# A change to a kernel

A Trainium2 kernel in Tile. Each change is traced through the code before it is run; then its result is given, and at the end why.

## The inputs

From the reference program:

~~~python
D_MODEL = 1024
BATCH = 1
SEQ = 512
DEPTH = 2
N_MEM = 256
RMS_EPS = 1e-6
N_SUBNORMS = 6
ML_HEADS = 4
ML_QK_DIM = D_MODEL // 2 // ML_HEADS
ML_V_DIM = D_MODEL // ML_HEADS
ML_CHUNK = 64
ML_GATE_CAP = 15.0
ML_IN_WIDTH = 2 * ML_HEADS * ML_QK_DIM + 2 * D_MODEL + 2 * ML_HEADS
SB_HEADS = 16
SB_HEAD_DIM = D_MODEL // SB_HEADS
SB_BLOCK = 128
XA_HEADS = 4
XA_HEAD_DIM = D_MODEL // XA_HEADS
D_FF = -(-8 * D_MODEL // (3 * 256)) * 256
N_ML_LAYERS = (DEPTH + 1) // 2
N_SB_LAYERS = DEPTH // 2
DEPTH_2 = 1
N_META = 16
HGRN_HEAD_V = 128
HGRN_WIDTH = D_MODEL // 2
HGRN_HEADS = HGRN_WIDTH // HGRN_HEAD_V
HGRN_EXPAND = 128
HGRN_KDIM = HGRN_HEADS * HGRN_EXPAND
CHUNK = 64
POOL_WINDOWS = (2, 4, 8, 16)
POOL_GROUPS = len(POOL_WINDOWS)
POOL_WIDTH = D_MODEL // 2
POOL_GROUP_DIM = POOL_WIDTH // POOL_GROUPS
D_FF_2 = 2816
CONV_WIDTH = 3
EPS = 1e-6
LOG_FLOOR = 1e-30
SPLITS = (HGRN_KDIM, HGRN_KDIM, HGRN_WIDTH, HGRN_WIDTH, POOL_WIDTH, D_MODEL, D_MODEL)
def setup_inputs(seed=0):
    out = dict(first_inputs(seed))
    for name, value in second_inputs(seed + 1).items():
        if name != "x":
            out[name + "_2"] = value
    return out
def setup_inputs(seed=0):
    import zlib
    import numpy as np
    out = dict(_drawn_inputs(seed))
    spreads = {}
    factors = {'ml_head_gain': 2.762,
     'meta_tokens_2': 2.862,
     'mix_norm_post_2': 3.044,
     'hgrn_out_norm_2': 5.481,
     'pool_scale_2': 4.024,
     'ffn_norm_post_2': 3.34,
     'ffn_conv_b_2': 8.0}
    for name, (base, spread) in spreads.items():
        noise = np.random.default_rng([zlib.crc32(name.encode()), seed]).standard_normal(out[name].shape)
        drawn = base * np.exp(spread * noise) if base else spread * noise
        out[name] = __import__('jax').numpy.asarray(drawn.astype(out[name].dtype))
    for name, factor in factors.items():
        out[name] = (out[name] * factor).astype(out[name].dtype)
    return out
~~~

## The kernel

This version passes the check below. Parts that the changes do not touch are left out, as marked.

~~~python
from collections import deque
from contextlib import ExitStack
import concourse.bass as bass
import concourse.tile as tile
from concourse import mybir
from concourse.masks import make_identity
from concourse._compat import with_exitstack
dt = mybir.dt
F32 = dt.float32
F32R = dt.float32r
BF16 = dt.bfloat16
U32 = dt.uint32
AF = mybir.ActivationFunctionType
ALU = mybir.AluOpType
AX = mybir.AxisListType
PSUM = bass.MemoryType.PSUM
P = 128
D = 1024
KC = D // P
S = 512
NM = 16
T = NM + S
EPS = 1e-6
FF = 2816
FC = FF // P
PH = ((0, 2), (2, 4), (4, 7), (7, 11))
HA = (16, 272)
HB = (272, 528)
SLOT = 1056
TABLES = {
# ... lines 31 to 38 left out
    def __init__(self, k, cls):
        self.k, self.cls = k, cls
    def free(self):
        self.k.free_slots[self.cls].append(self.i)
class K:
    def __init__(self, ctx, tc, I, out, dbg=None):
# ... lines 45 to 47 left out
        self.V, self.A, self.G, self.E = nc.vector, nc.scalar, nc.gpsimd, nc.tensor
        self.cp = ctx.enter_context(tc.tile_pool(name="cp", bufs=1))
        self.sp = ctx.enter_context(tc.tile_pool(name="sp", bufs=1))
        self.np_ = ctx.enter_context(tc.tile_pool(name="np", bufs=2))
        self.pp = ctx.enter_context(tc.tile_pool(name="pp", bufs=1, space=PSUM))
# ... lines 53 to 56 left out
        self.xT = self.cp.tile([P, KC, T], F32, tag="xT", name="xT")
        self.HN = self.cp.tile([P, KC, 2, T], F32R, tag="HN", name="HN")
# ... lines 59 to 61 left out
    def nm(self, s):
        self.cnt += 1
        return f"{s}_{self.cnt}"
    def new_ot(self, p, dtype=F32R):
        t = self.cp.tile([P, 2, 2, T], dtype, tag=f"OT{p}", name=self.nm("OT"))
        self.OT[2 * p], self.OT[2 * p + 1] = t[:, 0], t[:, 1]
        return t
    def partition(self, w, a):
        self.free_slots["W"] = deque(f"w{i}" for i in range(w))
        self.free_slots["A"] = deque(f"w{i}" for i in range(w, w + a))
        self.nw = w
    def weights(self, n):
        d = n - self.nw
        a, b = ("A", "W") if d > 0 else ("W", "A")
        for _ in range(abs(d)):
            self.free_slots[b].append(self.free_slots[a].popleft())
        self.nw = n
    def S(self, dtype=F32, cls="A", name="s"):
        s = Slot(self, cls)
        s.i = self.free_slots[cls].popleft()
        if isinstance(s.i, str):
            s.t = self.sp.tile([P, SLOT], dtype, tag=s.i, name=self.nm(name))
        else:
            s.t = s.i
            assert dtype == F32
        return s
    def set_banks(self, mm, at, o=0):
        self.banks["mm"] = deque(range(mm))
        self.banks["at"] = deque(range(mm, mm + at))
        self.banks["o"] = deque(range(mm + at, mm + at + o))
        self.banks["st"] = deque([7])
        assert mm + at + o <= 7
    def B(self, cls="mm"):
        i = self.banks[cls].popleft()
        self.banks[cls].append(i)
        return self.pp.tile([P, 512], F32, tag=f"b{i}", name=self.nm("ps"))
    def tmp(self, tag, shape, dtype=F32, bufs=2):
        return self.np_.tile([P] + list(shape), dtype, tag=tag, name=self.nm(tag), bufs=bufs)
    def dbg(self, name, ap):
        if name in self.dbg_out:
            self.nc.sync.dma_start(self.dbg_out[name], ap)
    def act(self, out, in_, func, **kw):
        st = TABLES.get(func)
        if st is not None and st != self.table:
            p = self.A.preload_act_table_set(st).ins
            for i in self.table_users:
                self.after(p, i)
            self.table, self.table_load, self.table_users = st, p, []
        r = self.A.activation(out, in_, func, **kw)
        if st is not None:
            self.after(r.ins, self.table_load)
            self.table_users.append(r.ins)
        return r
    def after(self, ins, prev):
        self.tc.add_manual_dep(
            ins,
            prev.name,
            mybir.DependencyInfo(mybir.DependencyClass.NoSync, mybir.DependencyReason.DATA),
            reason="table order",
        )
    def later(self, a, v):
        for i, prev in ((a, self.last_a), (v, self.last_v)):
            if i is not None:
                self.after(i, prev)
    def mm3(self, ps, l, r, start, stop):
        (lh, ll), (rh, rl) = l, r
        mm = self.E.matmul
        mm(ps, lh, rh, start=start, stop=False)
        mm(ps, lh, rl, start=False, stop=False)
        mm(ps, ll, rh, start=False, stop=stop)
    def loadw(self, src, k0, nk, c0, ncol, late=False):
        raw = self.S(F32, "W", "wr")
        hi = self.S(F32R, "W", "wh")
        lo = self.S(F32R, "W", "wl")
        n = nk * ncol
        v = lambda s: s.t[:, :n].rearrange("p (k c) -> p k c", k=nk)
        self.nc.sync.dma_start(v(raw), src[k0 * P : (k0 + nk) * P, c0 : c0 + ncol].rearrange("(k p) c -> p k c", p=P))
        ins = self.split(raw.t[:, :n], hi.t[:, :n], lo.t[:, :n])
        if late:
            self.later(*ins)
        raw.free()
        return [(k0 + i, v(hi)[:, i], v(lo)[:, i]) for i in range(nk)], [hi, lo]
    def wpair(self, src, c0, ncol=256, kr=(0, KC), late=False):
        per = max(1, 1024 // ncol)
        nk = kr[1] - kr[0]
        parts = -(-nk // per)
        step = -(-nk // parts)
        ks, slots = [], []
        for k0 in range(kr[0], kr[1], step):
            a, b = self.loadw(src, k0, min(step, kr[1] - k0), c0, ncol, late)
            ks += a
            slots += b
        return [(h, l) for _, h, l in ks], slots
    def lin(self, w, j, act, rng, evac, ncol=P):
        ps = self.B()[:, : rng[1] - rng[0]]
        n = len(w)
        for k in range(n):
            h, l = w[k]
            c = slice(j * P, j * P + P)
            a = act(k)
            self.mm3(ps, (h[:, c], l[:, c]), (a[0][:, rng[0] : rng[1]], a[1][:, rng[0] : rng[1]]), k == 0, k == n - 1)
        evac(ps)
    def lins(self, jobs, act, rng):
        ps = [self.B()[:, : rng[1] - rng[0]] for _ in jobs]
        n = len(jobs[0][0])
        for k in range(n):
            a = act(k)
            r = a[0][:, rng[0] : rng[1]], a[1][:, rng[0] : rng[1]]
            for p, (w, j, _) in zip(ps, jobs):
                c = slice(j * P, j * P + P)
                self.mm3(p, (w[k][0][:, c], w[k][1][:, c]), r, k == 0, k == n - 1)
        for p, (_, _, evac) in zip(ps, jobs):
            evac(p)
    def linN(self, w, act, t0, tn, evac):
        ncol = w[0][0].shape[-1]
        ps = self.B()[:tn, :ncol]
        n = len(w)
        for k in range(n):
            a = act(k)
            self.mm3(ps, (a[0][:, t0 : t0 + tn], a[1][:, t0 : t0 + tn]), w[k], k == 0, k == n - 1)
        evac(ps)
    def split(self, src, hi, lo, gain=None):
        return self.A.copy(hi, src).ins, self.V.tensor_sub(lo, src, hi.bitcast(F32)).ins
    def rstd(self, ss, n, dim, out, r2=None):
        n1 = lambda: self.tmp("n1", [272], bufs=5)[:, :n]
        V = self.V
        l, v = n1(), n1()
        if r2 is None:
            self.act(l, ss, AF.Ln, scale=1.0 / dim, bias=self.eps[:, 0:1])
            V.tensor_scalar(v, ss, 1.0 / dim, EPS, op0=ALU.mult, op1=ALU.add)
        else:
            V.scalar_tensor_tensor(v, ss, 1.0 / dim, r2, op0=ALU.mult, op1=ALU.mult)
            self.act(l, v, AF.Ln, bias=self.eps[:, 0:1])
            V.tensor_scalar_add(v, v, EPS)
        self.act(out, l, AF.Exp, scale=-0.5)
        t = n1()
        V.tensor_mul(t, out, out)
        V.scalar_tensor_tensor(t, t, -0.5, v, op0=ALU.mult, op1=ALU.mult)
        V.scalar_tensor_tensor(out, t, 1.5, out, op0=ALU.add, op1=ALU.mult)
    def new_rb(self):
        self.RB = self.tmp("rb", [T], bufs=2)
    def gsplit(self, c, rng, g):
        t0, t1 = rng
        x = self.xT[:, c, t0:t1]
        hi = self.HN[:, c, 0, t0:t1]
        self.A.mul(hi, x, g(c))
        self.V.scalar_tensor_tensor(self.HN[:, c, 1, t0:t1], x, g(c), hi.bitcast(F32), op0=ALU.mult, op1=ALU.subtract)
# ... lines 209 to 224 left out
    def rcols(self, t0s):
        rc = self.tmp("rc", [8], bufs=2)
        for i, (t0, tn) in enumerate(t0s):
            ps = self.B("st")
            self.E.transpose(ps[:tn, :P], self.RB[:, t0 : t0 + tn], self.ident)
            self.V.tensor_copy(rc[:tn, i : i + 1], ps[:tn, 0:1])
        return rc
    def postnorm(self, rng, y, yacc, rpre, after, step):
        t0, t1 = rng
        n = t1 - t0
        V = self.V
# ... lines 236 to 257 left out
    def hn(self, k):
        return self.HN[:, k, 0], self.HN[:, k, 1]
    def ot(self, k):
        return self.OT[k][:, 0], self.OT[k][:, 1]
    def outproj(self, ws, act, gpost, after, rngs, nf=1, pre=None, yprev=None, ext=None, fill=None):
# ... lines 263 to 322 left out
    def consts(self):
        V, A, G, nc = self.V, self.A, self.G, self.nc
        c = lambda name, shape, d=F32: self.cp.tile(shape, d, tag=name, name=name)
        self.ident = c("ident", [P, P])
        make_identity(nc, self.ident)
        self.ones = c("ones", [P, P])
        V.memset(self.ones, 1.0)
        self.eps = c("eps", [P, 1])
        V.memset(self.eps, EPS)
        gn = c("gn", [P, 256])
        I = self.I
# ... lines 334 to 349 left out
        def turn(i):
            st, rows, n, c0 = todo[i]
            r0 = 0
            for a in rows:
                (nc.sync if i else nc.scalar).dma_start(st[r0 : r0 + a.shape[0]], a)
                r0 += a.shape[0]
            ps = self.B("mm")
            self.E.transpose(ps[:, :n], st[:n], self.ident[:n, :n])
            self.last_a = A.copy(gn[:, c0 : c0 + n], ps[:, :n]).ins
        self.turn_gains, self.gr = turn, gr
        turn(0)
# ... lines 361 to 367 left out
    def masks(self):
        G, V = self.G, self.V
        c = lambda name, shape, d=F32: self.cp.tile(shape, d, tag=name, name=name)
# ... lines 371 to 384 left out
        G.iota(self.cnt_i, pattern=[[1, NM]], base=1, channel_multiplier=0)
    def more_consts(self):
        V, A = self.V, self.A
        c = lambda name, shape, d=F32: self.cp.tile(shape, d, tag=name, name=name)
# ... lines 389 to 394 left out
        self.mk_b, self.id_b, self.zb = (c(n, [P, P], BF16) for n in ("mk_b", "id_b", "zb"))
        self.later(A.copy(self.mk_b, s.t[:, 7 * P : 8 * P]).ins, None)
        self.later(A.copy(self.id_b, self.ident).ins, None)
        V.memset(self.zb, 0.0)
        s.free()
# ... lines 400 to 415 left out
    def fetch_x(self, hf):
        out = []
        for ti in (2 * hf, 2 * hf + 1):
            s = self.S(F32, "A", "xl")
            self.nc.sync.dma_start(s.t[:, :D], self.I["x"][0, ti * P : ti * P + P, :])
            out.append(s)
        return out
    def turn_x(self, hf, sl):
        g = self.g_norm(0, 0)
        t0 = NM + hf * 256
        for c in range(0, KC, 2):
            ps = self.B("mm" if c % 4 else "at")
            for j in range(2):
                for i in range(2):
                    self.E.transpose(ps[:, j * 256 + i * P :][:, :P], sl[i].t[:, (c + j) * P : (c + j + 1) * P], self.ident)
            for j in range(2):
                x = ps[:, j * 256 : j * 256 + 256]
# ... lines 433 to 436 left out
                ).ins
            cp = self.V.tensor_copy if c % 4 else self.A.copy
            cp(self.xT[:, c : c + 2, t0 : t0 + 256], ps.rearrange("p (c t) -> p c t", c=2))
        for s in sl:
            s.free()
    def memn(self):
        raw = []
        for m in range(2):
            s = self.S(F32, "A", "mem")
            self.nc.sync.dma_start(s.t[:, :D], self.I["mem"][0, m * P : m * P + P, :])
            j = self.S(F32, "A", "memj")
            ss = self.tmp("st1", [8], bufs=4)
            self.act(j.t[:, :D], s.t[:, :D], AF.Square, accum_out=ss[:, 0:1])
            j.free()
            self.act(ss[:, 1:2], ss[:, 0:1], AF.Ln, scale=1.0 / D, bias=self.eps[:, 0:1])
            self.act(ss[:, 2:3], ss[:, 1:2], AF.Exp, scale=-0.5)
            self.V.tensor_scalar(ss[:, 3:4], ss[:, 0:1], 1.0 / D, EPS, op0=ALU.mult, op1=ALU.add)
            self.V.tensor_mul(ss[:, 4:5], ss[:, 2:3], ss[:, 2:3])
            self.V.scalar_tensor_tensor(ss[:, 4:5], ss[:, 4:5], -0.5, ss[:, 3:4], op0=ALU.mult, op1=ALU.mult)
            self.V.scalar_tensor_tensor(ss[:, 5:6], ss[:, 4:5], 1.5, ss[:, 2:3], op0=ALU.add, op1=ALU.mult)
            self.V.tensor_scalar_mul(s.t[:, :D], s.t[:, :D], ss[:, 5:6])
            raw.append(s)
        out = []
        for c in range(0, KC, 2):
            o = self.S(F32R, "A", "memT")
            ps = self.B("mm")
            for i in range(2):
                for m in range(2):
                    self.E.transpose(ps[:, i * 256 + m * P : i * 256 + m * P + P], raw[m].t[:, (c + i) * P : (c + i + 1) * P], self.ident)
            ov = o.t[:, :1024].rearrange("p (c h t) -> p c h t", c=2, h=2)
            for i in range(2):
# ... lines 468 to 474 left out
    def kv(self, layer):
        mt, w0 = self.memn(), self.wpair(self.I["xa_w_kv"][layer], 0)
        yield
        W = self.I["xa_w_kv"][layer]
# ... lines 479 to 481 left out
        for p in range(4):
            w, sl = self.wpair(W, p * 256) if p else w0
            for j in range(2):
                self.lin(w, j, act, (0, 256), lambda ps: self.A.copy(part(0, p)[:, j * 256 : j * 256 + 256], ps))
            for s in sl:
                s.free()
            yield
        for p in range(4):
            w, sl = self.wpair(W, D + p * 256)
            for m in range(2):
                self.linN(w, act, m * P, P, lambda ps: self.A.copy(part(1, p)[:, m * 256 : m * 256 + 256], ps))
            for s in sl:
                s.free()
# ... lines 495 to 498 left out
    def xattn(self, layer):
        V, A, E = self.V, self.A, self.E
        W = self.I["xa_w_q"][layer]
        qs = {}
        def part(n, i):
            return self.OT[n].rearrange("p h t -> p (h t)")[:, i * 512 : i * 512 + 512].rearrange("p (h t) -> p h t", h=2)
        def kv_split(h):
            for i in range(2):
                d = self.OT[2 * h + i].rearrange("p h t -> p (h t)")[:, :1024].rearrange("p (i h t) -> p i h t", i=2, h=2)
                src = self.kv_part(i, h).rearrange("p (i t) -> p i t", i=2)
                self.split(src, d[:, :, 0], d[:, :, 1])
# ... lines 510 to 513 left out
        def q_evac(h, j):
            hi, lo = (s.t[:, j * 512 : j * 512 + 512] for s in qs[h])
            return lambda ps: self.split(ps, hi, lo)
        def att(h):
            qh, ql = (s.t[:, :1024].rearrange("p (c t) -> p c t", c=2) for s in qs[h])
            pT = [self.B("at") for _ in range(2)]
            for tp in range(2):
                ps = self.B("at")
                for i in range(2):
                    ts_ = slice((tp * 2 + i) * P, (tp * 2 + i) * P + P)
                    for c in range(2):
                        k = part(2 * h, c)
                        self.mm3(ps[:, i * 256 : i * 256 + 256], (qh[:, c, ts_], ql[:, c, ts_]), (k[:, 0], k[:, 1]), c == 0, c == 1)
                st = self.tmp("st1", [8], bufs=4)
                V.tensor_reduce(st[:, 0:2], ps.rearrange("p (i m) -> p i m", i=2), axis=AX.X, op=ALU.max)
                V.tensor_mul(st[:, 2:4], st[:, 0:2], rs[:, 4 + 2 * tp : 6 + 2 * tp])
                e = self.tmp("t", [528], bufs=4)[:, :512].rearrange("p (i m) -> p i m", i=2)
                for i in range(2):
                    r = rs[:, 2 * tp + i : 2 * tp + i + 1]
                    self.act(e[:, i], ps[:, i * 256 : i * 256 + 256], AF.Exp, scale=r, bias=st[:, 2 + i : 3 + i], accum_out=st[:, 4 + i : 5 + i])
                V.reciprocal(st[:, 6:8], st[:, 4:6])
                for i in range(2):
                    ti = tp * 2 + i
                    V.tensor_scalar_mul(e[:, i], e[:, i], st[:, 6 + i : 7 + i])
                    for m in range(2):
                        E.transpose(pT[m][:, ti * P : ti * P + P], e[:, i, m * P : m * P + P], self.ident)
            pts = [self.S(F32R, "A", "pT") for _ in range(2)]
            ph, pl = (s.t[:, :1024].rearrange("p (m t) -> p m t", m=2) for s in pts)
            for m in range(2):
                self.split(pT[m], ph[:, m], pl[:, m])
            for c in range(2):
                o = self.B("at")
                cs = slice(c * P, c * P + P)
                for m in range(2):
                    v = part(2 * h + 1, m)
                    self.mm3(o, (v[:, 0, cs], v[:, 1, cs]), (ph[:, m], pl[:, m]), m == 0, m == 1)
                n = 2 * h + c
                self.split(o, self.OT[n][:, 0, NM:T], self.OT[n][:, 1, NM:T])
            for s in (*pts, *qs[h]):
                s.free()
# ... lines 554 to 567 left out
    def ffn(self, gu, Wd, first, actf, gpost, after, rngs, down_rngs=None, pre=None, nf=1, nlead=2, ext=None):
# ... lines 569 to 571 left out
        def gu_pair(p):
            w = gu(p, 256)
            for rng in one(rngs):
                for j in range(2):
                    n = 2 * p + j
                    actf(w, n, j, rng, *hid(n))
            for x in w:
                for s in x[1]:
                    s.free()
# ... lines 581 to 589 left out
        if after is None:
# ... lines 591 to 593 left out
            for c0 in (0, 4):
                ps = self.B("mm")
                for c in range(4):
                    g = gpost(c0 + c).to_broadcast([P, P])
                    self.E.matmul(ps[:, c * P : c * P + P], g, self.ident, start=True, stop=True)
                self.A.copy(gb.t[:, c0 * P : c0 * P + 512], ps)
        def down_nat(ph):
            V, A = self.V, self.A
# ... lines 602 to 608 left out
            for q in range(2):
                w, sl = self.wpair(Wd, q * 512, 512, kr=(k0, k1))
                cs = slice(q * 512, q * 512 + 512)
                for ti in range(4):
                    d = ys[ti].t[:, cs]
                    def evac(ps):
                        if ph == 0:
                            A.copy(d, ps)
                            return
                        V.tensor_add(d, d, ps)
                        if last:
                            sq = self.tmp("t", [528], bufs=4)[:, :512]
                            self.act(sq, d, AF.Square, accum_out=sts[ti][:, q : q + 1])
                            if q == 0:
                                V.tensor_mul(d, d, gb.t[:, cs])
# ... lines 624 to 643 left out
        def down(ph):
# ... lines 645 to 651 left out
            for p in range(4):
                w, sl = ws(p * 256)
                for j in range(2):
                    for rng in one(down_rngs):
                        d = ys[p].t.rearrange("p (c t) -> p c t", c=2)[:, j, rng[0] : rng[1]]
                        if ph == 0:
                            self.lin(w, j, act, rng, lambda ps: self.A.copy(d, ps))
                        else:
                            self.lin(w, j, act, rng, lambda ps: self.V.tensor_add(d, d, ps))
# ... lines 661 to 670 left out
    def swiglu_gu(self, layer):
        W = self.I["ffn_w_gate_up"][layer]
        return lambda p, nc_: [self.wpair(W, p * nc_, nc_), self.wpair(W, FF + p * nc_, nc_)]
    def swiglu(self, w, n, j, rng, hi, lo):
        t0, t1 = rng
        sg = self.tmp("t", [528], bufs=4)[:, : t1 - t0]
        h = self.tmp("t", [528], bufs=4)[:, : t1 - t0]
        def gate(ps):
            self.V.tensor_mul(sg, ps, self.RB[:, t0:t1])
            self.act(sg, sg, AF.Silu)
        self.lin(w[0][0], j, self.hn, rng, gate)
        def up(ps):
            self.V.tensor_mul(h, sg, ps)
            self.split(h, hi[:, t0:t1], lo[:, t0:t1])
        self.lin(w[1][0], j, self.hn, rng, up)
    def mlstm(self):
        nc, V, A, E = self.nc, self.V, self.A, self.E
        I = self.I
        W = I["ml_w_in"][0]
        c = lambda name, shape, d=F32: self.cp.tile(shape, d, tag=name, name=name)
        x0 = self.fetch_x(0)
        x1 = self.fetch_x(1)
        self.consts()
        self.turn_x(0, x0)
        wo0 = self.wpair(W, 2048, late=True)
        self.masks()
        self.turn_x(1, x1)
        self.new_rb()
        self.xstat(HA)
        self.xstat(HB)
        self.set_banks(3, 4)
        def proj(h):
            qk = self.S(F32, "A", "qk")
            v = self.S(F32, "A", "v")
            rngs = ((NM, T),)
            wq, s1 = self.wpair(W, h * P, ncol=P)
            wk, s2 = self.wpair(W, 512 + h * P, ncol=P)
            wv, s3 = self.wpair(W, 1024 + h * 256)
            for ri, rng in enumerate(rngs):
                d = slice(rng[0] - NM, rng[1] - NM)
                self.lin(wq, 0, self.hn, rng, lambda ps: V.tensor_mul(qk.t[:, d], ps, self.RB[:, rng[0] : rng[1]]))
                self.lin(wk, 0, self.hn, rng, lambda ps: V.scalar_tensor_tensor(
                    qk.t[:, 512 + rng[0] - NM : 512 + rng[1] - NM], ps, float(P) ** -0.5, self.RB[:, rng[0] : rng[1]], op0=ALU.mult, op1=ALU.mult))
                for ti in range((rng[0] - NM) // P, (rng[1] - NM) // P):
                    self.linN(wv, self.hn, NM + ti * P, P, lambda ps: A.mul(v.t[:, ti * 256 : ti * 256 + 256], ps, rc[:, ti : ti + 1]))
            for s in s1 + s2 + s3:
                s.free()
            return qk, v
        def att(h, qk, v, og):
            q, k = qk.t[:, :512], qk.t[:, 512:1024]
            sel = self.ident[0:4, h : h + 1].to_broadcast([4, P])
            Mb = self.B("at")
            E.matmul(Mb, sel, M, start=True, stop=True)
            pt = [self.S(F32, "A", "P") for _ in range(2)]
            Ps = [pt[i // 2].t[:, (i % 2) * 512 : (i % 2) * 512 + 512 - i * P] for i in range(4)]
            for si in range(4):
                n0 = si * P
                w = 512 - n0
                sps = self.B("at")
                E.matmul(sps[:, :w], k[:, n0 : n0 + P], q[:, n0:], start=True, stop=True)
                dd = self.tmp("t", [528], bufs=4)
                V.scalar_tensor_tensor(dd[:, :P], Mb[:, n0 : n0 + P], acol[:, si, h : h + 1], mask, op0=ALU.subtract, op1=ALU.max)
                self.act(dd[:, :P], dd[:, :P], AF.Exp, scale=-1.0)
                if w > P:
                    self.act(dd[:, P:w], Mb[:, n0 + P :], AF.Exp, scale=-1.0, bias=acol[:, si, h : h + 1])
                V.tensor_mul(Ps[si], dd[:, :w], sps[:, :w])
            den = self.B("at")
            for si in range(4):
                E.matmul(den[:, si * P :], self.ones, Ps[si], start=si == 0, stop=si == 3)
            eb = self.B("at")
            E.matmul(eb, sel, em, start=True, stop=True)
            num = [self.B("at") for _ in range(2)]
            for c in range(2):
                for si in range(4):
                    E.matmul(num[c][:, si * P :], v.t[:, si * 256 + c * P : si * 256 + c * P + P], Ps[si], start=si == 0, stop=si == 3)
            da = self.tmp("t", [528], bufs=4)[:, :512]
            self.act(da, den, AF.Abs)
            V.tensor_max(da, da, eb)
            V.reciprocal(da, da)
            hv = qk.t[:, :1024].rearrange("p (c t) -> p c t", c=2)
            for c in range(2):
                V.tensor_mul(hv[:, c], da, num[c])
            sq = pt[0].t[:, :1024].rearrange("p (c t) -> p c t", c=2)
            self.act(sq, hv, AF.Square)
            for hf in range(2):
                ts_ = slice(hf * 256, hf * 256 + 256)
                ss = self.B("at")[:, :256]
                for c in range(2):
                    E.matmul(ss, self.ones, sq[:, c, ts_], start=c == 0, stop=c == 1)
                r = self.tmp("n1", [272], bufs=5)[:, :256]
                self.rstd(ss, 256, 256, r)
                for c in range(2):
                    n = 2 * h + c
                    V.scalar_tensor_tensor(hv[:, c, ts_], hv[:, c, ts_], self.g_head(n), r, op0=ALU.mult, op1=ALU.mult)
            ogv = og.t[:, :1024].rearrange("p (c t) -> p c t", c=2)
            V.tensor_mul(hv, hv, ogv)
            for c in range(2):
                self.split(hv[:, c], self.OT[2 * h + c][:, 0, NM:T], self.OT[2 * h + c][:, 1, NM:T])
            for s in (qk, v, og, *pt):
                s.free()
        ogs = []
        def og_job(wo, j, rng):
            d = ogs[-1].t[:, j * 512 + rng[0] - NM : j * 512 + rng[1] - NM]
            def oe(ps):
                V.tensor_mul(d, ps, self.RB[:, rng[0] : rng[1]])
                self.act(d, d, AF.Sigmoid)
            return wo, j, oe
        for h in range(4):
            ogs.append(self.S(F32, "A", "og"))
            (wo, s4) = self.wpair(W, 2048 + h * 256) if h else wo0
            for rng in (HA, HB) if h == 0 else ((NM, T),):
                if h == 0:
                    self.lins([og_job(wo, j, rng) for j in range(2)], self.hn, rng)
                else:
                    for j in range(2):
                        self.lin(wo, j, self.hn, rng, og_job(wo, j, rng)[2])
            for s in s4:
                s.free()
            if h == 0:
                mask = c("mlmask", [P, P])
                V.memset(mask, 0.0)
                self.G.affine_select(out=mask, in_=mask, pattern=[[1, P]], compare_op=ALU.is_ge, fill=1e4, base=0, channel_multiplier=-1)
                wg = self.S(F32, "A", "wg")
                wgv = wg.t[:, : KC * 64].rearrange("p (k c) -> p k c", k=KC)
                V.memset(wg.t[:, : KC * 64], 0.0)
                for i in range(2):
                    nc.scalar.dma_start(wgv[:, :, 32 * i : 32 * i + 4], W[:, 3072 + 4 * i : 3076 + 4 * i].rearrange("(k p) c -> p k c", p=P))
                bg = self.tmp("st1", [8], bufs=4)
                V.memset(bg, 0.0)
                for i in range(2):
                    nc.scalar.dma_start(bg[32 * i : 32 * i + 4, 0:1], I["ml_b_gate"][0, 4 * i : 4 * i + 4].rearrange("(p o) -> p o", o=1))
# ... lines 802 to 807 left out
                    o = ps[:64, rng[0] - NM : rng[1] - NM]
                    for k in range(KC):
                        a = self.hn(k)
                        self.mm3(o, (wgsv[:, 0, k], wgsv[:, 1, k]), (a[0][:, rng[0] : rng[1]], a[1][:, rng[0] : rng[1]]), k == 0, k == KC - 1)
                wg.free()
                wgs.free()
                gs = self.S(F32, "A", "gs")
                g2 = self.S(F32, "A", "g2")
                th, tmp = gs.t[:64, :512], gs.t[:64, 512:1024]
                V.tensor_mul(th, ps[:64], self.RB[:64, NM:T])
                self.act(th, th, AF.Tanh, scale=1.0 / 15, bias=bg[:64, 1:2])
        self.load_meta()
        self.more_consts()
        self.act(tmp[32:36], th[32:36], AF.Abs)
        self.act(tmp[32:36], tmp[32:36], AF.Exp, scale=-15.0)
        u, l = g2.t[:64, :512], g2.t[:64, 512:1024]
        V.tensor_scalar_add(u[32:36], tmp[32:36], 1.0)
        self.act(l[32:36], u[32:36], AF.Ln)
        V.scalar_tensor_tensor(u[32:36], u[32:36], -1.0, tmp[32:36], op0=ALU.add, op1=ALU.subtract)
        V.tensor_sub(l[32:36], l[32:36], u[32:36])
        V.tensor_scalar(tmp[32:36], th[32:36], 15.0, 0.0, op0=ALU.mult, op1=ALU.min)
        V.tensor_sub(l[32:36], tmp[32:36], l[32:36])
        gsb = self.S(F32, "A", "gsb")
        gsc = self.S(F32, "A", "gsc")
        lf, Bc = gsb.t[0:4, :512], gsb.t[0:4, 512:1024]
        M, em = gsc.t[0:4, :512], gsc.t[0:4, 512:1024]
        A.copy(lf, l[32:36])
        z = self.tmp("t", [528], bufs=4)[:, :512]
        V.memset(z[0:4], 0.0)
        V.tensor_tensor_scan(Bc, lf, z[0:4], 0.0, op0=ALU.add, op1=ALU.add)
        V.scalar_tensor_tensor(lf, th[0:4], 15.0, Bc, op0=ALU.mult, op1=ALU.subtract)
        V.tensor_tensor_scan(M, lf, z[0:4], 0.0, op0=ALU.max, op1=ALU.max)
        V.tensor_add(em, M, Bc)
        self.act(em, em, AF.Exp, scale=-1.0)
        acol = c("acol", [P, 4, 4])
        ps = self.B("at")
        for ti in range(4):
            E.transpose(ps[:, ti * 4 : ti * 4 + 4], lf[:, ti * P : ti * P + P], self.ident[:4, :4])
        V.tensor_copy(acol.rearrange("p a b -> p (a b)"), ps[:, :16])
        gs.free()
        g2.free()
        gsb.free()
        self.dbg("a", lf)
        self.dbg("M", M)
        rc = self.rcols([(NM + i * P, P) for i in range(4)])
        prev = None
        for h in range(4):
            cur = (*proj(h), ogs[h])
            if prev:
                att(h - 1, *prev)
            prev = cur
        att(3, *prev)
        gsc.free()
    def sb(self, first):
        nc, V, A, E, G = self.nc, self.V, self.A, self.E, self.G
        W = self.I["sb_w_qkv"][0]
        mk_b, id_b, zb = self.mk_b, self.id_b, self.zb
        vp = {}
        qk = {}
        def proj_v(g, w, rng):
            if g not in vp:
                vp[g] = [self.S(F32, "A", "v") for _ in range(2)]
                for s in vp[g]:
                    G.memset(s.t[:, :768].rearrange("p (a x) -> p a x", x=192)[:, :, 64:128], 0.0)
            for ti in range((rng[0] - NM) // P, (rng[1] - NM) // P):
                dst = vp[g][ti // 2].t[:, (ti % 2) * 384 : (ti % 2) * 384 + 384].rearrange("p (a x y) -> p a x y", a=2, y=64)[:, :, 0::2, :]
                self.linN(w, self.hn, NM + ti * P, P, lambda ps: A.mul(dst, ps.rearrange("p (a x y) -> p a x y", a=2, y=64), rc[:, ti : ti + 1]))
        def qk_parts(p):
            return qk[p].t[:, :1024], self.OT[p].rearrange("p h t -> p (h t)")[:, :1024]
        def qk_jobs(p, wq, wk, j, rng):
            if p not in qk:
                qk[p] = self.S(F32R, "A", "qk")
            hi, lo = qk_parts(p)
            n = rng[1] - rng[0]
            r = self.RB[:, rng[0] : rng[1]]
            def evac(i):
                d = slice(i * 512 + rng[0] - NM, i * 512 + rng[1] - NM)
                def f(ps):
                    x = self.tmp("t", [528], bufs=4)[:, :n]
                    if i:
                        V.tensor_mul(x, ps, r)
                    else:
                        V.scalar_tensor_tensor(x, ps, 0.125, r, op0=ALU.mult, op1=ALU.mult)
                    self.split(x, hi[:, d], lo[:, d])
                return f
            return [(wq, j, evac(0)), (wk, j, evac(1))]
        def proj_qk(p, wq, wk, j, rng):
            for w, j, evac in qk_jobs(p, wq, wk, j, rng):
                self.lin(w, j, self.hn, rng, evac)
        def att(g, j):
            p = 2 * g + j
            qs, ks = zip(*((x[:, :512], x[:, 512:]) for x in qk_parts(p)))
            o = self.B("o")
            E.matmul(o.rearrange("p (a t) -> p a t", a=4), zb, id_b.rearrange("p (a t) -> p a t", a=1).to_broadcast([P, 4, P]), start=True, stop=False)
            for ti in range(4):
                for od in range(2):
                    r = slice(64 * od, 64 * od + 64)
                    n = ti * P + P
                    tt = slice(ti * P, n)
                    zb_ = self.B("at")
                    z = zb_[:, :n]
                    w = max(n, 256)
                    self.mm3(zb_[:, :w], [x[r, tt] for x in qs], [x[r, :w] for x in ks], True, False)
                    E.matmul(z[:, tt], id_b, mk_b, start=False, stop=True)
                    u = self.S(F32, "A", "u")
                    b, nb = u.t[:, :n], u.t[:, 512 : 512 + n]
                    self.act(b, z, AF.Sigmoid)
                    self.act(nb, z, AF.Sigmoid, scale=-1.0)
                    rest = self.tmp("t", [528], bufs=4)
                    V.memset(rest[:, n : n + 1], 1.0)
                    V.tensor_tensor_scan(rest[:, :n][:, ::-1], nb[:, ::-1], nb[:, ::-1], 1.0, op0=ALU.mult, op1=ALU.min)
                    V.tensor_mul(b, b, rest[:, 1 : n + 1])
                    for si in range(ti + 1):
                        E.transpose(z[:, si * P : si * P + P], b[:, si * P : si * P + P], self.ident)
                    ab = nb
                    A.copy(ab, z)
                    for si in range(ti + 1):
                        vt = vp[g][si // 2].t[:, (si % 2) * 384 + j * 192 + 64 * od :][:, :P]
                        E.matmul(o[:, tt], vt, ab[:, si * P : si * P + P], start=False, stop=ti == 3 and od == 1 and si == ti)
                    u.free()
            self.split(o, self.OT[p][:, 0, NM:T], self.OT[p][:, 1, NM:T])
            qk[p].free()
# ... lines 930 to 959 left out
    def mix(self, first):
        nc, V, A, E, G = self.nc, self.V, self.A, self.E, self.G
        I = self.I
        W = I["w_in_2"][0]
        FA, FB = (0, 272), (272, 528)
        MA = (14, 272)
        lb, inv = self.lb, self.inv
        mk = [self.mk8[:, li] for li in range(7)]
        def load_qf(hd):
            return [self.wpair(W, c + hd * P, ncol=P) for c in (0, 512)]
# ... lines 970 to 977 left out
            def fe(ps):
                V.tensor_mul(f[:, t0:t1], ps, r)
                self.act(q[:, T + t0 : T + t1], f[:, t0:t1], AF.Sigmoid, scale=-1.0)
                self.act(f[:, t0:t1], f[:, t0:t1], AF.Sigmoid)
            return [(w[0][0], 0, lambda ps: V.tensor_mul(q[:, t0:t1], ps, r)), (w[1][0], 0, fe)]
        def proj_qf(hd, w, rng):
            for w, j, evac in qf_jobs(hd, w, rng):
                self.lin(w, j, self.hn, rng, evac)
        def full_qf(hd):
            w = load_qf(hd)
            for rng in (FA, FB):
                proj_qf(hd, w, rng)
            for x in w:
                for s in x[1]:
                    s.free()
        def sig(d, rng):
            def f(ps):
                V.tensor_mul(d, ps, self.RB[:, rng[0] : rng[1]])
                self.act(d, d, AF.Sigmoid)
            return f
        def proj_og(pr):
            og = self.S(F32, "A", "og")
            w, sl = self.wpair(W, 1536 + pr * 256)
            for j in range(2):
                for rng in (MA, FB):
                    self.lin(w, j, self.hn, rng, sig(og.t[:, j * T + rng[0] : j * T + rng[1]], rng))
            for s in sl:
                s.free()
            return og
        def proj_i(pr):
            iv = ivs[:, pr].rearrange("p h t -> p (h t)")
            im = self.tmp("im", [256], bufs=2)
            w, sl = self.wpair(W, 1024 + pr * 256)
            self.linN(w, self.hn, 0, NM, lambda ps: A.mul(im[:NM], ps, rc[:NM, 4:5]))
            for ti in range(4):
                self.linN(w, self.hn, NM + ti * P, P, lambda ps: A.mul(iv[:, ti * 256 : ti * 256 + 256], ps, rc[:, ti : ti + 1]))
            for s in sl:
                s.free()
            return iv, im
        qks, fsl = {}, {}
        def att(h_, og, iv, im):
# ... lines 1019 to 1025 left out
            sfs = self.S(F32, "A", "sf")
            sf, lf = sfs.t[:, :T], sfs.t[:, T:]
            tmp = self.tmp("t", [528], bufs=4)
            V.tensor_scalar_max(lf, f, 2.0**-40)
            self.act(lf, lf, AF.Ln)
            V.tensor_scalar(tmp, f, 2.0**40, 1.0, op0=ALU.mult, op1=ALU.min)
            self.act(tmp, tmp, AF.Ln)
            V.tensor_add(lf, lf, tmp)
            V.memset(sf, 0.0)
            V.tensor_mul(f, f, q)
# ... lines 1036 to 1038 left out
            def scores(kk, qq, li):
                ps = self.B("at")
                for i in range(4):
                    c = slice(NM + i * P, NM + i * P + P)
                    E.matmul(ps[:, i * P : i * P + P], kk[:, c], qq[:, c], start=True, stop=True)
                p3 = ps.rearrange("p (i t) -> p i t", i=4)
                meta = li < 4
                if meta:
                    pm = self.B("at")
                    E.matmul(pm[:NM, :P], kk[:, :NM], qq[:, :P], start=True, stop=True)
                if li < 0:
                    V.tensor_mul(av, p3, self.ident.rearrange("p (o t) -> p o t", o=1).to_broadcast([P, 4, P]))
                    V.tensor_mul(am, pm[:NM, :NM], self.ident[:NM, :NM])
                else:
                    V.copy_predicated(av, mk[li].rearrange("p (o t) -> p o t", o=1).to_broadcast([P, 4, P]), p3)
                    if meta:
                        V.copy_predicated(am, mk[li][:NM, :NM], pm[:NM, :NM])
# ... lines 1056 to 1059 left out
            for li in range(0, 9):
# ... lines 1061 to 1065 left out
                if li > 0:
                    X = xs.t[:, (li % 2) * T : (li % 2) * T + T]
                    xv = vw(X)
                    self.act(xv[:, :, 0], vw(sf)[:, :, 0], AF.Exp)
                    self.act(xv[:, :, 1], vw(lf)[:, :, 1], AF.Exp)
                    V.tensor_mul(xv[:, :, 0], xv[:, :, 0], vw(k)[:, :, 0])
                    V.tensor_mul(xv[:, :, 1], xv[:, :, 1], vw(q)[:, :, 1])
                    if li < 7:
                        scores(X, X, li)
                    else:
                        ps = self.B("at")
                        xt = lambda i, m=1: X[:, NM + i * P : NM + i * P + m * P]
                        if li == 7:
                            E.matmul(ps[:, :P], xt(0), xt(1), start=True, stop=True)
                            E.matmul(ps[:, P : 2 * P], xt(2), xt(3), start=True, stop=True)
                            A.copy(cr.t[:, :256], ps[:, :256])
                        else:
                            E.matmul(ps[:, :256], xt(0), xt(2, 2), start=True, stop=True)
                            E.matmul(ps[:, 256:], xt(1), xt(2, 2), start=True, stop=True)
                            A.copy(cr.t[:, 256:768], ps)
                le, ri = vw(lf)[:, :, 0, h - 1 : h], vw(lf)[:, :, 1, h - 1 : h]
                V.tensor_add(vw(sf)[:, :, 0], vw(sf)[:, :, 0], ri.to_broadcast([P, nb, h]))
                V.tensor_add(vw(lf)[:, :, 1], vw(lf)[:, :, 1], le.to_broadcast([P, nb, h]))
            X = xs.t[:, T:]
            self.act(X[:, :NM], sf[:, :NM], AF.Exp)
            self.act(X[:, NM:T], lf[:, NM:], AF.Exp)
            V.tensor_mul(X[:, :NM], X[:, :NM], k[:, :NM])
            V.tensor_mul(X[:, NM:T], X[:, NM:T], q[:, NM:])
            ps = self.B("at")
            E.matmul(ps[:NM], X[:, :NM], X[:, NM:T], start=True, stop=True)
            Pm = acc.t[:NM, T : T + 512]
            A.copy(Pm, ps[:NM])
            o = self.B("at")
            it = lambda i: iv[:, i * 256 + j * P : i * 256 + j * P + P]
            imj = im[:NM, j * P : j * P + P]
            E.matmul(o, imj, Pm, start=True, stop=False)
            for i in range(4):
                E.matmul(o[:, i * P : i * P + P], it(i), av[:, i], start=False, stop=False)
            E.matmul(o[:, P : 2 * P], it(0), cr.t[:, :P], start=False, stop=False)
            E.matmul(o[:, 3 * P :], it(2), cr.t[:, P : 2 * P], start=False, stop=False)
            E.matmul(o[:, 2 * P :], it(0), cr.t[:, 256:512], start=False, stop=False)
            E.matmul(o[:, 2 * P :], it(1), cr.t[:, 512:768], start=False, stop=True)
            om = self.B("at")
            E.matmul(om[:, :NM], imj, am, start=True, stop=True)
            ob = sfs.t[:, :T]
            A.copy(ob[:, NM:], o)
            A.copy(ob[:, :NM], om[:, :NM])
            sq = sfs.t[:, T:]
            self.act(sq, ob, AF.Square)
            for t0, t1 in (MA, FB):
                n = t1 - t0
                ss = self.B("at")[:, :n]
                E.matmul(ss, self.ones, sq[:, t0:t1], start=True, stop=True)
                r = self.tmp("n1", [272], bufs=5)[:, :n]
                self.rstd(ss, n, P, r)
                oc = ob[:, t0:t1]
                V.scalar_tensor_tensor(oc, oc, self.g_onorm(h_), r, op0=ALU.mult, op1=ALU.mult)
# ... lines 1123 to 1126 left out
        def pool(pr):
            w, sl = self.wpair(W, 2048 + pr * 256)
            for j in range(2):
# ... lines 1130 to 1145 left out
                for rng in (MA, FB):
                    t0, t1 = rng
                    ps = self.B("at")[:, : t1 - t0]
                    E.matmul(ps, pj, dst[:, t0:t1], start=True, stop=True)
                    f = self.tmp("t", [528], bufs=4)[:, : t1 - t0]
                    A.mul(f, ps, self.g_pool(g))
# ... lines 1152 to 1168 left out
        def gate(gi, p):
            d = self.S(F32, "A", "sg")
            w, sl = self.wpair(W, 2560 + gi * D + p * 256)
            for j in range(2):
                for rng in (MA, FB):
                    o = d.t[:, j * T + rng[0] : j * T + rng[1]]
                    self.lin(w, j, self.hn, rng, lambda ps: V.tensor_mul(o, ps, self.RB[:, rng[0] : rng[1]]))
            for s in sl:
                s.free()
            gates[p, gi] = d
# ... lines 1179 to 1222 left out
    def convglu(self, w, n, j, rng, hi, lo):
        V, A = self.V, self.A
# ... lines 1225 to 1228 left out
        def gate(t0, t1, g0):
            def f(ps):
                V.tensor_mul(x[:, g0:t1], ps, self.RB[:, g0:t1])
                self.act(y[:, t0:t1], x[:, t0:t1], AF.Identity, scale=self.g_cw(2)(n), bias=self.g_cb(n))
                for d in (1, 2):
                    V.scalar_tensor_tensor(y[:, t0:t1], x[:, t0 - d : t1 - d], self.g_cw(2 - d)(n), y[:, t0:t1], op0=ALU.mult, op1=ALU.add)
                self.act(y[:, t0:t1], y[:, t0:t1], AF.Gelu_apprx_tanh)
            return f
# ... lines 1237 to 1242 left out
        def up(ps):
            V.tensor_mul(h, y[:, t0:t1], ps)
            self.split(h, hi[:, t0:t1], lo[:, t0:t1])
# ... lines 1246 to 1248 left out
    def residual_out(self):
        out = []
        for ti in range(4):
            s = self.S(F32, "A", "xn")
            for hf in range(2):
                ps = self.B("mm")
                for c in range(4):
                    self.E.transpose(ps[:, c * P : c * P + P], self.xT[:, hf * 4 + c, NM + ti * P : NM + ti * P + P], self.ident)
                self.A.copy(s.t[:, hf * 512 : hf * 512 + 512], ps)
            out.append(s)
        for c in range(0, KC, 2):
            self.free_slots["A"].append(self.xT[:, c : c + 2].rearrange("p c t -> p (c t)"))
        return out
    def load_meta(self):
        s = self.S(F32, "A", "meta")
        self.nc.sync.dma_start(s.t[:NM, :D], self.I["meta_tokens_2"])
        ps = self.B("at")
        for c in range(KC):
            self.E.transpose(ps[:, c * NM : c * NM + NM], s.t[:NM, c * P : c * P + P], self.ident[:NM, :NM])
        self.V.tensor_copy(self.xT[:, :, :NM], ps[:, : KC * NM].rearrange("p (c t) -> p c t", c=KC))
        s.free()
@with_exitstack
def model_kernel(ctx, tc, I, out, dbg=None, stop=None):
    k = K(ctx, tc, I, out, dbg)
    halves = (HA, HB)
    k.partition(11, 11)
    k.set_banks(4, 3)
    k.mlstm()
    for l in range(2):
        if l == 1:
            k.sb(first)
        if stop == f"mix{l}":
            return
        k.set_banks(6, 1)
        k.weights(10)
        wo = I["ml_w_out"][0] if l == 0 else I["sb_w_out"][0]
        kv = k.kv(l)
        k.outproj(
            lambda c0: k.wpair(wo, c0), k.ot, k.g_norm(l, 1), k.g_norm(l, 2), halves, nf=4, pre=lambda: next(kv), fill=kv
        )
        k.dbg(f"x{l}1", k.xT)
        for _ in kv:
            pass
        k.set_banks(3, 4)
        k.weights(12)
        k.xattn(l)
        gu = k.swiglu_gu(l)
        k.set_banks(6, 1)
        k.weights(18)
        first = k.outproj(
            lambda c0: k.wpair(I["xa_w_o"][l], c0), k.ot, k.g_norm(l, 3), k.g_norm(l, 4), halves, nf=1, pre=lambda: [gu(0, P)]
        )
        k.dbg(f"x{l}2", k.xT)
        if l == 0:
            wn = I["sb_w_qkv"][0]
            pre = lambda: [[k.wpair(wn, c + p * P, P) for c in (0, D)] for p in range(2)]
            aft, ext = k.g_norm(1, 0), None
        else:
            wn = I["w_in_2"][0]
            pre = lambda: [k.wpair(wn, c, P) for c in (0, 512, P, 512 + P)]
            aft, ext = k.g_mixpre, 0
        first = k.ffn(
            gu, I["ffn_w_down"][l], first, k.swiglu, k.g_norm(l, 5), aft, halves, pre=pre, nf=2, nlead=4, ext=ext
        )
        k.dbg(f"x{l}3", k.xT)
    k.mix(first)
    k.set_banks(6, 1)
    k.weights(18)
    wg = lambda p, nc_: [k.wpair(I["ffn_w_gate_2"][0], p * nc_, nc_), k.wpair(I["ffn_w_up_2"][0], p * nc_, nc_)]
    m2 = ((14, 272), HB)
    first = k.outproj(lambda c0: k.wpair(I["w_out_2"][0], c0), k.hn, k.g_mixpost, k.g_fpre, m2, nf=1, pre=lambda: [wg(0, P)])
    k.dbg("x4", k.xT)
    k.gates = {}
    k.weights(14)
    k.ffn(wg, I["ffn_w_down_2"][0], first, k.convglu, k.g_fpost, None, halves, nlead=2)
_INS = [
# ... lines 1325 to 1330 left out
def kernel(**inputs):
# ... lines 1332 to 1338 left out
    for name in _INS:
        a = _np.ascontiguousarray(inputs[name])
        arrays[f"in_{name}_dram"] = a
        I[name] = nc.dram_tensor(f"in_{name}_dram", a.shape, _mybir.dt.from_np(a.dtype), kind="ExternalInput").ap()
    out = nc.dram_tensor("out_0_dram", (1, S, D), F32, kind="ExternalOutput").ap()
# ... lines 1344 to 1348 left out
~~~

## The check

Each version is built for the chip and then run in the instruction-level simulator with its race detector on. The run must end, and the outputs must be finite and agree with the reference within bounds. A version can fail by a data race, a semaphore race, a deadlock, NaN or inf, wrong values, a read of memory that it has not written, or a refusal by the build. The simulator fills memory that was never written with NaN and refuses most reads of bytes that still belong to an earlier tile. Tile gives a tile its slot at its first write; tiles of one tag take their slots in the order in which the code first writes them, while other ready work may be reordered; a deadlock over slots is found when the kernel is built.

## Change 1, to the kernel above

~~~diff
--- before.py
+++ after.py
@@ -718,9 +718,9 @@
             return qk, v
         def att(h, qk, v, og):
             q, k = qk.t[:, :512], qk.t[:, 512:1024]
-            sel = self.ident[0:4, h : h + 1].to_broadcast([4, P])
+            sel = pick[:, h : h + 1].to_broadcast([36, P])
             Mb = self.B("at")
-            E.matmul(Mb, sel, M, start=True, stop=True)
+            E.matmul(Mb, sel, gsr.t[:36, :512], start=True, stop=True)
             pt = [self.S(F32, "A", "P") for _ in range(2)]
             Ps = [pt[i // 2].t[:, (i % 2) * 512 : (i % 2) * 512 + 512 - i * P] for i in range(4)]
             for si in range(4):
@@ -735,10 +735,13 @@
                     self.act(dd[:, P:w], Mb[:, n0 + P :], AF.Exp, scale=-1.0, bias=acol[:, si, h : h + 1])
                 V.tensor_mul(Ps[si], dd[:, :w], sps[:, :w])
             den = self.B("at")
-            for si in range(4):
-                E.matmul(den[:, si * P :], self.ones, Ps[si], start=si == 0, stop=si == 3)
+            tot = self.tmp("t", [528], bufs=4)[:, :512]
+            A.copy(tot[:, :P], Ps[0][:, :P])
+            for si in range(1, 4):
+                V.tensor_add(tot[:, si * P :], (tot if si > 1 else Ps[0])[:, si * P :], Ps[si])
+            E.matmul(den, self.ones, tot, start=True, stop=True)
             eb = self.B("at")
-            E.matmul(eb, sel, em, start=True, stop=True)
+            E.matmul(eb, sel, gsr.t[:36, 512:1024], start=True, stop=True)
             num = [self.B("at") for _ in range(2)]
             for c in range(2):
                 for si in range(4):
@@ -752,11 +755,11 @@
                 V.tensor_mul(hv[:, c], da, num[c])
             sq = pt[0].t[:, :1024].rearrange("p (c t) -> p c t", c=2)
             self.act(sq, hv, AF.Square)
+            V.tensor_add(sq[:, 0], sq[:, 0], sq[:, 1])
             for hf in range(2):
                 ts_ = slice(hf * 256, hf * 256 + 256)
                 ss = self.B("at")[:, :256]
-                for c in range(2):
-                    E.matmul(ss, self.ones, sq[:, c, ts_], start=c == 0, stop=c == 1)
+                E.matmul(ss, self.ones, sq[:, 0, ts_], start=True, stop=True)
                 r = self.tmp("n1", [272], bufs=5)[:, :256]
                 self.rstd(ss, 256, 256, r)
                 for c in range(2):
@@ -847,8 +850,14 @@
         gs.free()
         g2.free()
         gsb.free()
-        self.dbg("a", lf)
-        self.dbg("M", M)
+        gsr = self.S(F32R, "A", "gsr")
+        V.memset(gsr.t[:36, :1024].bitcast(F32), 0.0)
+        A.copy(gsr.t[0:4, :1024], gsc.t[0:4, :1024])
+        V.tensor_sub(gsc.t[0:4, :1024], gsc.t[0:4, :1024], gsr.t[0:4, :1024].bitcast(F32))
+        A.copy(gsr.t[32:36, :1024], gsc.t[0:4, :1024])
+        gsc.free()
+        pick = c("pick", [36, 4], F32R)
+        V.tensor_add(pick, self.ident[:36, 0:4], self.ident[:36, 32:36])
         rc = self.rcols([(NM + i * P, P) for i in range(4)])
         prev = None
         for h in range(4):
@@ -857,7 +866,7 @@
                 att(h - 1, *prev)
             prev = cur
         att(3, *prev)
-        gsc.free()
+        gsr.free()
     def sb(self, first):
         nc, V, A, E, G = self.nc, self.V, self.A, self.E, self.G
         W = self.I["sb_w_qkv"][0]
~~~

### Trace

1. The hunks in order.
 - Hunk 1, `att`: `sel` becomes `pick[:, h : h + 1]` broadcast to [36, 128]. `Mb` is one matmul against `gsr.t[:36, :512]`, in an "at" bank.
 - Hunk 2: four `den` matmuls become `tot` (tag "t", [528], 4 buffers), one A copy, three V adds and one matmul. `eb` reads `gsr.t[:36, 512:1024]`.
 - Hunk 3: `sq[:, 0]` gains `sq[:, 1]` in place, and each `ss` needs one matmul.
 - Hunk 4: two `dbg` calls go. New slot `gsr` (F32R, class A), memset, two A copies, one V sub, an early `gsc.free()`, new constant `pick` [36, 4] F32R.
 - Hunk 5: `gsr.free()` replaces `gsc.free()`.

2. Contents of `pick`. `V.tensor_add(pick, self.ident[:36, 0:4], self.ident[:36, 32:36])` gives 1 at row r, column h when r = h or r = 32 + h. For h = 0 these are rows 0 and 32; for h = 3, rows 3 and 35. Rows 4 to 31 are 0. `ident` is written in `consts` by `make_identity`. Both inputs start at partition 0, so the different-quadrant hazard does not arise. The name is bound in `mlstm` before the first `att(h - 1, *prev)`. `c` is still the lambda there, since `acol = c(...)` uses it just above and the `for c` loops belong to nested functions.

3. Contents of `gsr`. The memset covers rows 0 to 35, columns 0 to 1023. Next, `A.copy(gsr.t[0:4, :1024], gsc.t[0:4, :1024])` puts the rounded M and em in rows 0 to 3. Then `V.tensor_sub` leaves the remainder in `gsc`, and the second copy puts it in rows 32 to 35. Are all bytes of `gsc` written? M is columns 0 to 511, from the scan. `em` is 512 to 1023, from `V.tensor_add(em, M, Bc)` and then Exp. Yes. Partition 0 to 32 is a quadrant-aligned move, the reverse of `A.copy(lf, l[32:36])`. Every operand of the new matmuls over rows 0:36 is written, so no NaN enters through 0 × NaN.

4. Does anything need the old M or em after the in-place subtract? Their remaining readers were `Mb`, `eb` and the removed `dbg`. `acol` comes from `lf`, which lives in `gsb`, and its transposes are issued before the release. The subtract is ordered after the first copy because it reads `gsr`, and after the copy's read of `gsc` by the tracked write-after-read dependency. This closes.

5. Value of `Mb`. For h = 2 the product is gsr[2] + gsr[34], the rounded value plus its rounded remainder, each multiplied by exactly 1 and added in fp32. This is the same two-part form that `split` makes. `eb` gets the same for em, on columns 512 to 1023. Precision is close to fp32.

6. Matmul legality. Both operands are F32R, K = 36 from partition 0, 128 output columns, N = 512, which is one 2 KiB bank. The stationary operand has a zero step in the free dimension, as the old `sel` had, and dim 0 steps one row. The Trainium skill's requirement that partitions come from dim 0 alone is met. One open point: the memset goes through `.bitcast(F32)`, so rows 4 to 31 of an F32R operand have an F32 producer. Could a builder check on rounded producers refuse it? Zero is the same in both forms, and no printed line shows such a check. The Trainium skill does not say. It stays a residual risk, not a finding.

7. `den`. `Ps[0]` is 512 wide, `Ps[1]` 384, `Ps[2]` 256, `Ps[3]` 128.
 - Copy: tot[0:128] = Ps0[0:128].
 - si = 1: tot[128:512] = Ps0[128:512] + Ps1.
 - si = 2: tot[256:512] += Ps2.
 - si = 3: tot[384:512] += Ps3.
 Each column of `tot` is written before it is read, and the widths agree. The ones-matmul over `tot` equals the old accumulated sum up to fp32 order. One `start=True, stop=True` covers the bank and leaves no stale written-bits in play.

8. Tag "t" has four buffers. In one `att` the order is dd0, dd1, dd2, dd3, tot, da. `tot` needs dd0's slot, whose last reader is `V.tensor_mul(Ps[0], ...)`. `da` needs dd1's slot, last read by the multiply into `Ps[1]`. Neither reader waits on `tot` or `da`. In the next head dd0 takes dd2's slot, dd1 takes dd3's, dd2 takes `tot`'s and dd3 takes `da`'s. Do `tot` and `da` get released without the later head? `tot` ends at the `den` matmul and `da` at the two multiplies into `hv`. Those wait only on their own head, so there is no slot cycle.

9. PSUM banks. "at" is banks 3 to 6. The count of `B("at")` calls per head is unchanged: Mb, four sps, den, eb, two num, two ss. With Mb at bank 3, sps3 returns to bank 3 while the si = 3 reads of `Mb` come later in the code. Is that a cycle? Those reads need `Mb`, `acol`, `mask` and dd3's slot, not sps3, so they can be scheduled ahead of the sps3 matmul. dd3's slot was last `da`'s in the preceding head, or an older temporary in the first, so it does not depend on sps3 either. `den` takes bank 4 after sps0 is read. The new chain copy, add, add, add, den waits on `Ps[3]` and hence on sps3, which is free to proceed. `eb` takes sps1's bank, num the banks of sps2 and sps3, whose readers all precede. This closes.

10. Class A slots: 11. At `gsr` the live ones are four og, `gsc` and then `gsr`: 6, while gs, g2 and gsb are freed before. Then `gsc` goes: 5. At h = 1, `proj(1)` and `att(0)` give 4 og + gsr + 2 qk/v pairs (4) + 2 pt = 11, the same as with `gsc` held. The rotation order shifts, but each `popleft` still finds a slot. The slot that `gsc` leaves is released after the copy into rows 32:36, which waits on nothing later. After `att(3)`, `gsr.free()` returns the last one, so later `weights` calls see the same counts.

11. `sq`. `V.tensor_add(sq[:, 0], sq[:, 0], sq[:, 1])` is an exact overlap of output and input, element on element, not a shifted one. Both halves are written by the Square over 1024 columns. The Square overwrites `pt[0]` after the num matmuls have read it, by tracked dependency, and the new `tot` adds also read `pt[0]` before it. The two `ss` halves read columns 0:256 and 256:512 of the sum, giving the former result.

12. Space. `pick` adds 16 bytes a partition before padding and `tot` uses an existing tag. The growth is small. The gains matrix, the masks and the body of `__init__` are partly left out and not touched by the diff.

13. Weighing. No ordering, slot, bank or value fault was found. The riskiest new access is the `Mb` matmul over `gsr.t[:36, :512]`, whose rows 4 to 31 come only from `V.memset(gsr.t[:36, :1024].bitcast(F32), 0.0)`. That line closes it for initialisation and value. The remaining doubt is a builder rule on the F32 producer. The forecast is that the version passes.

Verdict before the run: it passes the check (chance of passing: 82 in 100).

### Result

The version passed the check.

## Why change 1 passed

A near version was refused by the build:

~~~text
AssertionError: memset: ap has dtype dt.float32r, which MEMSET cannot write (the compiler back end fails NEFF generation with NCC_IXCG864, an ISA check); memset a float32 bitcast of the access pattern instead, ap.bitcast(dt.float32), which fills it with the constant's float32 bits (a float32r matmul truncates the low 12 mantissa bits of whatever the tile holds)
  line 1354, in kernel: model_kernel(tc, I, out)
  line 1285, in model_kernel: k.mlstm()
  line 854, in mlstm: V.memset(gsr.t[:36, :1024], 0.0)
~~~

From that version to this one:

~~~diff
--- before.py
+++ after.py
@@ -852,5 +852,5 @@
         gsb.free()
         gsr = self.S(F32R, "A", "gsr")
-        V.memset(gsr.t[:36, :1024], 0.0)
+        V.memset(gsr.t[:36, :1024].bitcast(F32), 0.0)
         A.copy(gsr.t[0:4, :1024], gsc.t[0:4, :1024])
         V.tensor_sub(gsc.t[0:4, :1024], gsc.t[0:4, :1024], gsr.t[0:4, :1024].bitcast(F32))
~~~

The place closest to a refusal was the zero fill of `gsr`, an F32R slot. In the near version, `V.memset(gsr.t[:36, :1024], 0.0)` gave MEMSET a float32r access pattern. The builder's assertion names exactly that, says the back end cannot generate it, and asks for a float32 bitcast. This version differs only in `.bitcast(F32)`, and it built and ran. The rule comes from the message, not from a skill page. Zero has the same bits in both dtypes, so the message's note that a float32r matmul truncates the low 12 mantissa bits costs nothing here.

The fill cannot simply be left out. The two copies write rows 0 to 3 and 32 to 35, while `Mb` and `eb` contract over rows 0 to 35. Rows 4 to 31 get finite bytes only from the memset, and `pick` weights them with 0. Without it the simulator would refuse the matmuls' read there, because the bytes still belong to an earlier tile (not run).

The values hold because `V.tensor_sub` leaves the remainder of M and em, and `pick` adds row h and row 32 + h with weight 1. `tot` sums widths 512, 384, 256 and 128 at their own offsets, so one matmul with `self.ones` gives the old `den`.

On a chip. No chip run of this version is shown, and a pass in the simulator leaves that open.

The trace in hindsight. The forecast was right. Step 3, with step 13, decided it by tying rows 4 to 31 to the memset; step 6 put the build risk on the same line. The result settles step 6's doubt: a float32 bitcast fill of an F32R tile that feeds a matmul is accepted, while the near version shows that the builder checks the memset's own dtype. The slot count of 11 at `att(0)` recounts correctly as 4 + 1 + 4 + 2, and so do the 11 "at" requests a head. Step 9's "With Mb at bank 3" is a guess, since earlier "at" requests, some in left-out lines, set the start; its argument needs only that `sps3` reuses the bank of `Mb`.

To carry over. When a change zero-fills a float32r tile so that a matmul can contract over unused rows, check that the memset's own access pattern is bitcast to float32 and that it covers every contracted row that no copy writes.
